# A change to a kernel

A Trainium2 kernel in raw Bass. Each change is traced through the code before it is run; then its result is given, and at the end why.

## The inputs

From the reference program:

~~~python
D_MODEL = 1024
BATCH = 1
SEQ = 256
DEPTH = 1
ATTN_HEADS = 8
ATTN_KV_GROUPS = 2
HEAD_DIM = 64
IDX_HEADS = 4
IDX_DIM = 64
TOPK_MAX = 256
Q_BLOCK = 128
NUM_BUCKETS = 32
MAX_DISTANCE = 128
HGRN_HEADS = 4
HGRN_DIM = 128
HGRN_CHUNK = 64
CONV_W = 512
CONV_K = 3
D_FF = 4 * D_MODEL
ATTN_W = ATTN_HEADS * HEAD_DIM
KV_W = ATTN_KV_GROUPS * HEAD_DIM
HGRN_W = HGRN_HEADS * HGRN_DIM
N_BRANCH = 3
EPS = 1e-6
SPLITS = (ATTN_W, KV_W, KV_W,
          IDX_HEADS * IDX_DIM, IDX_DIM, IDX_HEADS,
          HGRN_W, HGRN_W, HGRN_W, HGRN_W,
          CONV_W, CONV_W, CONV_W,
          N_BRANCH * D_MODEL)
D_IN_PROJ = sum(SPLITS)
DEPTH_2 = 2
CHUNK = 64
QBLOCK = 128
H_FOX = 8
H_CHK = 8
N_LEFT_CHUNKS = 8
BAND = (N_LEFT_CHUNKS + 1) * CHUNK
REL_CLIP = 256
N_REL = CHUNK - 1 + REL_CLIP + 1
FORGET_BIAS = 3.0
H_SB = 8
H_MLA = 8
Q_LORA = 384
KV_LORA = 256
NOPE_DIM = 64
ROPE_DIM = 32
V_DIM = 64
ROPE_THETA = 10000.0
D_FF_2 = 4 * D_MODEL
N_EVEN = (DEPTH_2 + 1) // 2
def setup_inputs(seed=0):
    out = dict(first_inputs(seed))
    for name, value in second_inputs(seed + 1).items():
        if name != "x":
            out[name + "_2"] = value
    return out
def setup_inputs(seed=0):
    import zlib
    import numpy as np
    out = dict(_drawn_inputs(seed))
    spreads = {}
    factors = {'q_norm_g': 8.0,
     'k_norm_g': 8.0,
     'hgrn_norm_g': 8.0,
     'ln_mlp_g': 3.003,
     'norm_mix_2': 2.672,
     'rel_bias_2': 4.986,
     'q_norm_2': 8.0,
     'kv_norm_2': 7.033}
    for name, (base, spread) in spreads.items():
        noise = np.random.default_rng([zlib.crc32(name.encode()), seed]).standard_normal(out[name].shape)
        drawn = base * np.exp(spread * noise) if base else spread * noise
        out[name] = __import__('jax').numpy.asarray(drawn.astype(out[name].dtype))
    for name, factor in factors.items():
        out[name] = (out[name] * factor).astype(out[name].dtype)
    return out
~~~

## The kernel

This version passes the check below. Parts that the changes do not touch are left out, as marked.

~~~python
from contextlib import ExitStack
import concourse.bass as bass
import numpy as np
from concourse import mybir
F32 = mybir.dt.float32
F32R = mybir.dt.float32r
I32 = mybir.dt.int32
ALU = mybir.AluOpType
ACT = mybir.ActivationFunctionType
AX = mybir.AxisListType
P = 128
S = 256
TT = S // P
D = 1024
KT = D // P
# ... lines 16 to 25 left out
HB = 32
# ... lines 27 to 69 left out
JOBS, UNITS = plan()
# ... lines 71 to 88 left out
def model(nc, stream, const, small, pos, relb, rb2, gfin, x_in, scratch, out):
    with ExitStack() as ctx:
# ... lines 91 to 93 left out
        def sem(name):
            if name not in sems:
                sems[name] = ctx.enter_context(nc.semaphore(name))
            return sems[name]
# ... lines 98 to 102 left out
        Y = [sb("y_hi", [P, 2, 4, S], F32R), sb("y_lo", [P, 2, 4, S], F32R)]
        Y8 = [y[:].rearrange("p a b c -> p (a b) c") for y in Y]
        cst = sb("cst", [P, N_CONST])
        sml = sb("sml", [P, N_SMALL])
        bm = sb("bm", [P, 8, 3 * P])
# ... lines 108 to 110 left out
        ps = ctx.enter_context(nc.psum_tensor("ps", [P, 8, 512], F32))
        W0, W1, W2, W3 = 4, 5, 6, 7
# ... lines 113 to 120 left out
        def c3(ap, **k):
            return ap.rearrange("p (a b) -> p a b", **k)
        def cs(col, n=P):
            return cst[:, col:col + n]
        hz = c3(area(1024, 0), a=4)
        hqf = c3(area(1024), a=4)
        hin = c3(area(1024), a=TT)
        hE = area(1024)
        hW = area(1024)
# ... lines 130 to 150 left out
        khT = c3(hz.rearrange("p a b -> p (a b)"), a=TT)
        ho = c3(hF, a=TT)
        up_e = cbT.rearrange("p a b -> p (a b)").rearrange("p (a b) -> p a b", a=TT)
        mixed = arena[:, 9 * 1024 + 512:9 * 1024 + 512 + 2048].rearrange("p (a b) -> p a b", a=TT)
# ... lines 155 to 158 left out
        ir0 = c3(hE[:, 0:512], a=4)
        ir1 = c3(hW, a=4)
# ... lines 161 to 163 left out
        y_tok = qraw
# ... lines 165 to 217 left out
        def last_unit(name):
            return JOBS[name]["u0"] + JOBS[name]["n"] - 1
        by_vector = ("fq", "fk", "bq", "bk", "sq", "sk")
        emptied = [n for n in JOBS if JOBS[n]["kind"] in "TF" and not n.startswith("wo") and n not in by_vector]
        count, evac_no = 0, {}
        for n in JOBS:
# ... lines 224 to 226 left out
            elif JOBS[n]["kind"] == "M":
                evac_no[n] = count
                count += NG
        pair_of, c = {}, 0
        for n in JOBS:
            pair_of[n] = c % 2
# ... lines 233 to 238 stand in the diff
        def _(sp):
            for t in range(TT):
                sp.dma_start(x[:, t, :], x_in[t * P:(t + 1) * P, :]).then_inc(sem(f"x_in{t}"), 16)
            sp.dma_start(cst[:, 0:P], const[:, 0:P]).then_inc(sem("id_in"), 16)
# ... lines 243 to 252 left out
            for u in range(RAW, JOBS["mlp0"]["u0"] + 60):
                load(u)
            sp.dma_start(Hank2, bass.AP(rb2.tensor, 0, [[1, P], [400, 8], [1, S]])).then_inc(sem("hank"), 16)
            for u in range(JOBS["mlp0"]["u0"] + 60, UNITS):
                load(u)
                if u == JOBS["mlp2"]["u0"] + 30:
# ... lines 259 to 264 left out
        def _(pe):
# ... lines 266 to 271 left out
            order = [n for n in JOBS]
            pairs = []
            for n in order:
                k = JOBS[n]["kind"]
# ... lines 276 to 282 left out
                    pairs += [((n, 0), None), ((n, 1), None)]
            idx = {n: i for i, (n, _) in enumerate(pairs)}
            def pair_free(key):
                i = idx[key]
# ... lines 287 to 293 stand in the diff
                    j["bank"] = pair_free(name)
                pe.wait_ge(sem("lo_done"), u + 1)
                b = j["bank"]
                if j["kind"] == "F":
                    o = ps[:, b + k // 2, (k % 2) * S:(k % 2 + 1) * S]
# ... lines 299 to 304 stand in the diff
                    kts = range(k * j["kpu"], min((k + 1) * j["kpu"], j["nkt"]))
                    for t in range(TT):
                        for kt in kts:
                            c = (kt - kts[0]) * w
# ... lines 309 to 314 stand in the diff
                return hT[0][:, kt, c], hT[1][:, kt, c]
            def y_of(slot):
                def f(kt, t):
                    c = slice(t * P, (t + 1) * P)
                    return Y[0][:, slot, kt, c], Y[1][:, slot, kt, c]
                return f
            def tr(o, i, n=P):
                return pe.transpose(o, i, cst[0:n, C_ID:C_ID + n])
            def turn_x(i, half):
                for b in (2 * half, 2 * half + 1):
                    for t in range(TT):
                        if b == 2 * half:
                            pe.wait_ge(sem("x_ok"), 4 * (i - 1) + TT * half + t + 1)
                        for k in (2 * b, 2 * b + 1):
# ... lines 329 to 334 stand in the diff
                for b in range(4):
                    for k in (2 * b, 2 * b + 1):
                        for t in range(TT):
                            m = tr(ps[:, W0 + b, (k % 2) * S + t * P:(k % 2) * S + (t + 1) * P],
# ... lines 339 to 342 left out
            def att_logits(a, n, q, k):
                t, h = divmod(n, 8)
# ... lines 345 to 348 left out
                pe.matmul(ps[:, W0 + n % 2, 0:w], q(h, t), k(h, w), start=True, stop=True).then_inc(sem("att_qk"), 1)
            def att_turn(a, n):
# ... lines 351 to 355 left out
                for kt in range(t + 1):
                    m = tr(ps[:, W2, kt * P:(kt + 1) * P], Pb[:, n % 2, kt * P:(kt + 1) * P])
                m.then_inc(sem("att_tr"), 1)
            def att_values(a, n, v):
                t, h = divmod(n, 8)
# ... lines 361 to 368 left out
            def att_step(a, n, q, k, v):
                if n == 0:
                    att_logits(a, 0, q, k)
                if n < 15:
                    att_logits(a, n + 1, q, k)
                att_turn(a, n)
                if n >= 1:
                    att_values(a, n - 1, v)
                if n == 15:
                    att_values(a, 15, v)
            def tok_to_feat(src):
                for b in range(2):
                    for k in (2 * b, 2 * b + 1):
                        for t in range(TT):
                            m = tr(ps[:, W0 + b, (k % 2) * S + t * P:(k % 2) * S + (t + 1) * P],
# ... lines 384 to 394 left out
            def hgrn(hd, stage):
                if stage == 0:
                    pe.wait_ge(sem("hg_f"), 1)
                    for t in range(TT):
                        c = slice(t * P, (t + 1) * P)
                        m = pe.matmul(ps[:, W0, c], c3(hW, a=4)[:, hd, c], c3(hF, a=4)[:, hd, c],
                                      start=True, stop=True)
                    m.then_inc(sem("hg_a"), 1)
                    for t in range(TT):
                        c = slice(t * P, (t + 1) * P)
                        m = tr(ps[:, W1, c], c3(hX, a=4)[:, hd, c])
                    m.then_inc(sem("hg_kt"), 1)
                elif stage == 1:
                    pe.wait_ge(sem("hg_i4"), hd + 1)
                    pe.wait_ge(sem("hg_ktc"), hd + 1)
                    for t in range(TT):
                        m = pe.matmul(ps[:, W2 if t == 0 else W1, :], khT[:, t, hd * P:(hd + 1) * P], i4[:, t, :],
                                      start=True, stop=True)
                        m.then_inc(sem("hg_u"), 1)
                else:
                    pe.wait_ge(sem("hg_am"), hd + 1)
                    if hd >= 1:
                        pe.wait_ge(sem("hg_oc"), hd)
                    for t in range(TT):
                        o = ps[:, W3, t * P:(t + 1) * P]
                        m = pe.matmul(o, hA[:, t, :], hin[:, t, hd * P:(hd + 1) * P], start=True, stop=True)
                        for b in range(P // HB):
                            n = t * (P // HB) + b
                            if n == 0:
                                continue
                            pe.wait_ge(sem("hg_s"), 7 * hd + n)
                            m = pe.matmul(ps[b * HB:(b + 1) * HB, W3, t * P:(t + 1) * P],
                                          c3(hE, a=4)[:, hd, n * HB:(n + 1) * HB], hS[:, n, :],
                                          start=False, stop=True, skip_group_check=True)
                    m.then_inc(sem("hg_o"), 1)
            seq = []
            for name in ("aq", "akv", "iqk", "hf", "hq", "hi", "cc", "ch", "cb", "hg"):
                seq += [(name, k, h_all) for k in range(JOBS[name]["n"])]
            for b, slot in ((2, 0), (1, 1), (0, 0)):
                for nm, X in ((f"g{b}0", h_all), (f"g{b}1", h_all), (f"u{b}0", y_of(slot)), (f"u{b}1", y_of(slot))):
                    seq += [(nm, k, X) for k in range(JOBS[nm]["n"])]
# ... lines 436 to 442 stand in the diff
                    pe.matmul(ps[0:8, W0, 0:384], stat[0:32, 232:240], cst[0:32, C_OH:C_OH + 384],
                              start=True, stop=True).then_inc(sem("t5_ps"), 1)
                if u == 9:
                    pe.wait_ge(sem("qk_n"), 1)
                    pe.wait_ge(sem("t5_row"), 1)
                    for t in range(TT):
                        m = tr(ps[:, W0, t * P:(t + 1) * P], kvw[:, t, 0:P])
                    for j in range(4):
                        for t in range(TT):
                            m = tr(ps[:, W1 + j // 2, (j % 2) * S + t * P:(j % 2) * S + (t + 1) * P],
                                   qraw[:, t, j * P:(j + 1) * P])
                    m.then_inc(sem("qk_tr"), 1)
                if u == 10:
                    pe.wait_ge(sem("evac"), evac_no["iqk"] + 1)
                    pe.wait_ge(sem("qk_T"), 1)
                    for t in range(TT):
                        w = P * (t + 1)
                        for h in range(4):
                            g = slice(64 * (h % 2), 64 * (h % 2) + 64)
                            o = ps[:, (W2 if t == 0 else W0) + h % 2, (h // 2) * w:(h // 2 + 1) * w]
                            m = pe.matmul(o, iqk[g, h // 2, t * P:(t + 1) * P], iqk[g, 2, 0:w], start=True, stop=True)
                        m.then_inc(sem("idx"), 1)
                if u == 22:
                    pe.wait_ge(sem("hank"), 16)
                    pe.wait_ge(sem("idx_r"), 2)
                    for g in range(4):
                        pe.matmul(ps[:, W0 + g, :], cs(C_FLIP), Hank[:, 2 * g:2 * g + 2, :],
                                  start=True, stop=True).then_inc(sem("bm_ps"), 1)
                if 24 <= u < 40:
# ... lines 472 to 498 stand in the diff
            def mlp(i):
                base = JOBS[f"mlp{i}"]["u0"]
                def up(g, u):
                    b = pair_free((f"mlp{i}", g))
                    for k in range(4):
                        pe.wait_ge(sem("lo_done"), u + k + 1)
                        o = ps[:, b + k // 2, (k % 2) * S:(k % 2 + 1) * S]
                        for kt in range(KT):
                            if g == 0 and k == 0 and kt % 2 == 0:
                                pe.wait_ge(sem("n_lo"), 4 * (2 * i + 1) + kt // 2 + 1)
                            m = three(o, wsl(u + k, kt * P, (kt + 1) * P), h_all(kt), kt == 0, kt == KT - 1)
                        m.then_inc(sem("used"), 1)
                def down(g, u):
                    pe.wait_ge(sem("m_lo"), NG * i + g + 1)
                    for k in range(4):
                        pe.wait_ge(sem("lo_done"), u + k + 1)
                        half = k // 2
                        for t in range(TT):
                            for q in range(2):
                                kt = 2 * (k % 2) + q
                                m = three(ps[:, W0 + TT * half + t, :], y_of(g % 2)(kt, t),
# ... lines 520 to 533 left out
            def out_unit(name, k):
                j = JOBS[name]
                u = j["u0"] + k
                kh, half, q = k // 4, (k // 2) % 2, k % 2
                if k in (0, 2):
                    j[half] = pair_free((name, half))
                pe.wait_ge(sem("lo_done"), u + 1)
                for t in range(TT):
                    for kk in range(2):
                        kt = 2 * q + kk
                        m = three(ps[:, j[half] + t, :], y_of(kh)(kt, t), wsl(u, kk * 512, (kk + 1) * 512),
# ... lines 545 to 552 left out
            def spread_rs(i):
                pe.wait_ge(sem("n_rs"), i)
                pe.wait_ge(sem("n_lo"), 8 * i + 4)
                for t in range(TT):
                    m = pe.matmul(ps[:, W3, t * P:(t + 1) * P], rs[:, t:t + 1].to_broadcast([P, P]), cs(C_ID),
# ... lines 558 to 566 left out
            seq = [(n, k) for n in ("fq", "fa", "fk", "fv", "bq", "bk", "bv") for k in range(JOBS[n]["n"])]
            for u, (name, k) in enumerate(seq):
                unit(name, k, h_all, 2 if u == 0 else None)
                if u == 1:
                    spread_rs(1)
                if u == 5:
                    pe.wait_ge(sem("fx_n"), 1)
                    pe.matmul(ps[:, W0, 0:8], cs(C_TRI), fa[:, 0, :], start=True, stop=True)
                    pe.matmul(ps[:, W0, 8:16], cs(C_ONE), fa[:, 0, :], start=True, stop=False)
                    pe.matmul(ps[:, W0, 8:16], cs(C_TRI), fa[:, 1, :], start=False, stop=True).then_inc(sem("fx_cn"), 1)
                for h in range(2 * (u - 6), 2 * (u - 5)) if 6 <= u < 10 else ():
# ... lines 578 to 580 left out
                    pe.matmul(ps[:, b, 0:S], fa[:, 0, h:h + 1].to_broadcast([P, P]), cst[:, C_TRI:C_TRI + S],
                              start=True, stop=True)
                    pe.matmul(ps[:, b, P:S], fa[:, 1, h:h + 1].to_broadcast([P, P]), cs(C_TRI),
                              start=False, stop=True, skip_group_check=True).then_inc(sem("fx_bc"), 1)
                if u == 11:
                    pe.wait_ge(sem("fx_bm"), 8)
                    pe.wait_ge(sem("hank"), 32)
                    for g in range(4):
                        pe.matmul(ps[:, W0 + g, :], cs(C_FLIP), Hank2[:, 2 * g:2 * g + 2, :],
# ... lines 590 to 658 left out
            for u, (name, k) in enumerate(seq):
                if name == "uq0" and k == 0:
                    pe.wait_ge(sem("la_lo"), 1)
                X = {"uq0": lat(0, 3), "uq1": lat(0, 3), "kn": lat(1, 2), "vn": lat(1, 2)}.get(name, h_all)
# ... lines 663 to 701 left out
        def _(act):
# ... lines 703 to 707 left out
            def hi(u):
# ... lines 709 to 713 left out
                act.activation(whi[:, u % RING, :], raw[:, u % RAW, :], ACT.Copy).then_inc(sem("hi_done"), 1)
            def evac(name, dst, func=ACT.Copy, scale=1.0, wait=None, rows=None):
                j = JOBS[name]
                b = 2 * pair_of[name]
                act.wait_ge(sem("used"), last_unit(name) + 1)
# ... lines 719 to 725 left out
                if rows is not None:
# ... lines 727 to 731 left out
            def hi_x(i, b):
                act.wait_ge(sem("n_tr"), 4 * i + b + 1)
                for k in (2 * b, 2 * b + 1):
                    m = act.activation(hT[0][:, k, :], ps[:, W0 + b, (k % 2) * S:(k % 2 + 1) * S], ACT.Copy,
                                       scale=sml[:, GAIN[i] + k:GAIN[i] + k + 1])
                m.then_inc(sem("n_hi"), 1)
            def squares(i, half):
                for t in range(TT):
                    c = TT * half + t
                    act.wait_ge(sem("x_ok"), 4 * (i - 1) + c + 1)
                    act.activation(junk, x[:, t, half * 512:(half + 1) * 512], ACT.Square,
                                   accum_out=ss[:, c:c + 1]).then_inc(sem("n_ss"), 1)
                    act.wait_ge(sem("n_ss"), TT + 4 * (i - 1) + c + 1)
            def norm(i, half):
                hi_x(i, 2 * half)
                hi_x(i, 2 * half + 1)
                squares(i, half)
# ... lines 749 to 752 left out
            def att_step(a, n):
                def exps(n):
                    N = 16 * a + n
                    w = P * (n // 8 + 1)
                    act.wait_ge(sem("att_nmx"), N + 1)
                    if n >= 2:
                        act.wait_ge(sem("att_tr"), N - 1)
                    act.activation(Pb[:, n % 2, 0:w], Lb[:, n % 2, 0:w], ACT.Exp, bias=nmx[:, n:n + 1],
                                   accum_out=sums[:, n:n + 1]).then_inc(sem("att_exp"), 1)
                def copy(n):
                    N = 16 * a + n
                    w = P * (n // 8 + 1)
                    act.wait_ge(sem("att_tr"), N + 1)
                    if n >= 2:
                        act.wait_ge(sem("att_pv"), N - 1)
                    act.activation(PTb[:, n % 2, 0:w], ps[:, W2, 0:w], ACT.Copy).then_inc(sem("att_ptc"), 1)
                exps(n)
                if n >= 1:
                    copy(n - 1)
                if n == 15:
                    copy(15)
            def y_hi(no, slot):
                act.wait_ge(sem("y_tr"), no + 1)
                for b in range(2):
                    m = act.activation(Y[0][:, slot, 2 * b:2 * b + 2, :], ps[:, W0 + b, :], ACT.Copy)
                m.then_inc(sem("y_hi"), 1)
# ... lines 779 to 790 left out
            L1 = {
                "aq": (qraw, ACT.Copy, 1.0, ()), "akv": (kvw, ACT.Copy, 1.0, ()), "iqk": (iqk, ACT.Copy, 1.0, ()),
                "hf": (hz, ACT.Copy, 1.0, ()), "hq": (hqf, ACT.Copy, 1.0, ()),
                "hi": (hin, ACT.Copy, 1.0, ()), "cc": (ccT, ACT.Copy, 1.0, ()), "ch": (chT, ACT.Copy, 1.0, ()),
                "cb": (cbT, ACT.Copy, 1.0, ()), "hg": (hgt, ACT.Copy, 1.0, ()),
            }
            for i, b in enumerate((2, 1, 0)):
                for half in range(2):
                    w = (("bm_ps", 4),) if i == 0 else (("mixed", 2 * i),)
                    L1[f"g{b}{half}"] = (gate[:, :, half * 512:(half + 1) * 512], ACT.Exp, -1.0, w)
                    no = 2 * i + half
# ... lines 802 to 809 stand in the diff
                        g = L1[ends[u]][0]
                        act.wait_ge(sem("evac"), evac_no[ends[u]] + 1)
                        link(act.activation(g, g, ACT.Ln, bias=bias1))
                        act.activation(g, g, ACT.Exp, scale=-1.0).then_inc(sem("g_ok"), 1)
                if u == 3:
                    act.wait_ge(sem("t5_ps"), 1)
                    act.activation(t5_row, ps[0:8, W0, 0:384], ACT.Copy).then_inc(sem("t5_row"), 1)
# ... lines 817 to 823 left out
                if u == 9:
                    act.wait_ge(sem("qk_tr"), 1)
                    act.activation(kTd, ps[:, W0, 0:S], ACT.Copy, scale=sml[:, G_K:G_K + 1])
                    act.activation(qTd, ps[:, W1:W1 + 2, :].rearrange("p a (b c) -> p (a b) c", b=2), ACT.Copy,
                                   scale=g8).then_inc(sem("qk_T"), 1)
                if u == 10:
                    for t in range(TT):
                        act.wait_ge(sem("idx"), t + 1)
# ... lines 832 to 853 stand in the diff
                                       ps[:, W1, 0:S].rearrange("p (a b) -> p a b", a=TT),
                                       ACT.Copy).then_inc(sem("hg_ktc"), 1)
                    if stage == 2:
                        act.wait_ge(sem("hg_o"), hd + 1)
# ... lines 858 to 880 stand in the diff
            def mlp(i):
                base = JOBS[f"mlp{i}"]["u0"]
                def up(g, u):
# ... lines 884 to 912 left out
            ends = {last_unit(n): n for n in L2}
            base = JOBS["fq"]["u0"]
            for u in range(25):
# ... lines 916 to 922 left out
                if 13 <= u < 25:
                    for n in range((u - 13) * 4 // 3, (u - 12) * 4 // 3):
                        att_step(1, n)
            y_hi(2, 0)
            for n in range(16):
                if n % 4 == 0:
                    hi(base + 25 + n // 4 + LEAD)
                att_step(2, n)
# ... lines 931 to 937 left out
            base = JOBS["sq"]["u0"]
            L3 = {"cq": cqt, "ckv": ckt, "sv": sv, "uq0": qtk[:, :, 0:512], "uq1": qtk[:, :, 512:768],
                  "kn": knt, "vn": vnt}
            ends = {last_unit(n): n for n in L3}
            n3 = JOBS["wob"]["u0"] - base
# ... lines 943 to 947 left out
            def sb_second(h):
                act.wait_ge(sem("sb_r"), h + 1)
                act.activation(sbt[:, h % 2, :], ps[:, W0 + h % 2, 0:384], ACT.Exp).then_inc(sem("sb_a"), 1)
                if h % 2:
                    act.wait_ge(sem("sb_v"), h + 1)
                    act.activation(Y[0][:, 0, h // 2, :], ps[:, W2 + (h // 2) % 2, 0:S],
                                   ACT.Copy).then_inc(sem("sb_hi"), 1)
# ... lines 955 to 977 left out
            for c, (dst, scale) in enumerate(((qTm, 96.0 ** -0.5), (qTm, 96.0 ** -0.5), (kTm, 1.0), (kTm, 1.0))):
                act.wait_ge(sem("ml_tr"), c + 1)
                h = 4 * (c % 2)
                act.activation(dst[0:96, h:h + 4, :], ps[0:96, W2:W2 + 2, :].rearrange("p a (b c) -> p (a b) c", b=2),
                               ACT.Copy, scale=scale).then_inc(sem("ml_T"), 1)
# ... lines 983 to 994 left out
        def _(pool):
# ... lines 996 to 1001 left out
            for hd in range(4):
                for t in range(TT):
                    if hd >= 1:
                        pool.wait_ge(sem("hg_u"), TT * hd)
# ... lines 1006 to 1010 left out
        def _(dve):
# ... lines 1012 to 1016 left out
            def lo(u):
# ... lines 1018 to 1020 left out
                dve.tensor_tensor(wlo[:, u % RING, :], raw[:, u % RAW, :], whi[:, u % RING, :].bitcast(F32),
                                  ALU.subtract).then_inc(sem("lo_done"), 1)
# ... lines 1023 to 1033 left out
            def lo_x(i, b):
                dve.wait_ge(sem("n_hi"), 4 * i + b + 1)
                for k in (2 * b, 2 * b + 1):
                    m = dve.scalar_tensor_tensor(hT[1][:, k, :], ps[:, W0 + b, (k % 2) * S:(k % 2 + 1) * S],
                                                 sml[:, GAIN[i] + k:GAIN[i] + k + 1],
                                                 hT[0][:, k, :].bitcast(F32), ALU.mult, ALU.subtract)
# ... lines 1040 to 1051 left out
            def evac_v(name, dst, scale):
                dve.wait_ge(sem("used"), last_unit(name) + 1)
                b = 2 * pair_of[name]
                dve.scalar_tensor_tensor(dst, ps[:, b:b + 2, :].rearrange("p a (b c) -> p (a b) c", b=2), scale,
                                         rsB.unsqueeze(1).to_broadcast([P, 4, S]), ALU.mult,
# ... lines 1057 to 1060 left out
            def att_step(a, n, bias):
                t, h = divmod(n, 8)
                N = 16 * a + n
                w = P * (t + 1)
                dve.wait_ge(sem("att_qk"), N + 1)
                if n >= 2:
                    dve.wait_ge(sem("att_exp"), N - 1)
                link(dve.tensor_tensor_reduce(Lb[:, n % 2, 0:w], ps[:, W0 + n % 2, 0:w], bias(h, t), 1.0, -3e38,
                                              ALU.add, ALU.max, mx[:, n:n + 1]))
                dve.tensor_scalar(nmx[:, n:n + 1], mx[:, n:n + 1], -1.0, None, ALU.mult).then_inc(sem("att_nmx"), 1)
            def att_close(a, t, y):
                N = 16 * a + 8 * t
                dve.wait_ge(sem("att_exp"), N + 8)
                link(dve.reciprocal(rsum[:, 8 * t:8 * t + 8], sums[:, 8 * t:8 * t + 8]))
                dve.wait_ge(sem("att_pv"), N + 8)
                i = dve.tensor_tensor(y[:, t, :].rearrange("p (a b) -> p a b", a=8),
                                      ps[:, W3, :].rearrange("p (a b) -> p a b", a=8),
                                      rsum[:, 8 * t:8 * t + 8].unsqueeze(2).to_broadcast([P, 8, 64]), ALU.mult)
                i.then_inc(sem("att_on"), 1)
            def y_lo(no, slot):
                dve.wait_ge(sem("y_hi"), no + 1)
                for b in range(2):
                    m = dve.tensor_tensor(Y[1][:, slot, 2 * b:2 * b + 2, :], ps[:, W0 + b, :].rearrange("p (a b) -> p a b", a=2),
                                          Y[0][:, slot, 2 * b:2 * b + 2, :].bitcast(F32), ALU.subtract)
# ... lines 1085 to 1103 left out
            def conv_tap(ct):
                c = ccT[:, ct, :]
                acc = chT[:, ct, :]
                w = sml[:, G_CONV + 3 * ct:G_CONV + 3 * ct + 3]
                link(dve.tensor_tensor(c, c, acc, ALU.mult))
                link(dve.tensor_scalar(acc, c, w[:, 2:3], None, ALU.mult))
                link(dve.scalar_tensor_tensor(acc[:, 1:S], c[:, 0:S - 1], w[:, 1:2], acc[:, 1:S], ALU.mult, ALU.add))
                link(dve.scalar_tensor_tensor(acc[:, 2:S], c[:, 0:S - 2], w[:, 0:1], acc[:, 2:S], ALU.mult, ALU.add))
                m = dve.tensor_tensor(cv_y[:, ct, :], cbT[:, ct, :], acc, ALU.mult)
                if ct == 3:
                    m.then_inc(sem("cv_y"), 1)
                else:
                    link(m)
            def flat(v):
                return v.rearrange("p a b -> p (a b)")
            def mix(no):
                half = no % 2
                m = mixed[:, :, half * 512:(half + 1) * 512]
                g = gate[:, :, half * 512:(half + 1) * 512]
                name = f"u{2 - no // 2}{half}"
                dve.wait_ge(sem("g_ok"), no + 1)
                dve.wait_ge(sem("evac"), evac_no[name] + 1)
                if no < 2:
                    dve.tensor_tensor(m, up_e, g, ALU.mult).then_inc(sem("mixed"), 1)
# ... lines 1128 to 1134 stand in the diff
                    link(dve.tensor_tensor(hE, flat(qraw), flat(qraw), ALU.mult))
                    link(dve.tensor_reduce(st20[:, 0:16], c3(hE, a=16), AX.X, ALU.add))
                    e4 = hE[:, 0:256].rearrange("p (a b c) -> p a b c", a=TT, b=2)
                    k4 = kvw[:, :, 0:P].rearrange("p a (b c) -> p a b c", b=2)
                    link(dve.tensor_tensor(e4, k4, k4, ALU.mult))
                    link(dve.tensor_reduce(st20[:, 16:20], c3(hE[:, 0:256], a=4), AX.X, ALU.add))
                    dve.tensor_scalar(nt20, st20, 1.0 / 64, EPS, ALU.mult, ALU.add).then_inc(sem("qk_v"), 1)
                if u == 8:
                    dve.wait_ge(sem("qk_r"), 1)
                    refine(rs20, nt20, st20)
                    q16 = flat(qraw).rearrange("p (a b) -> p a b", a=16)
                    dve.tensor_tensor(q16, q16, rs20[:, 0:16].unsqueeze(2).to_broadcast([P, 16, 64]), ALU.mult)
                    k4 = kvw[:, :, 0:P].rearrange("p a (b c) -> p a b c", b=2)
                    r4 = rs20[:, 16:20].rearrange("p (a b) -> p a b", a=TT).unsqueeze(3).to_broadcast([P, TT, 2, 64])
# ... lines 1149 to 1167 left out
                if u == 22:
                    for g in range(4):
                        dve.wait_ge(sem("bm_ps"), g + 1)
                        b2 = ps[:, W0 + g, :].rearrange("p (a b) -> p a b", a=2)
                        dve.tensor_tensor(bm[:, 2 * g:2 * g + 2, 0:P], b2[:, :, P:S],
                                          imask[:, 0:P].unsqueeze(1).to_broadcast([P, 2, P]), ALU.add)
                        m = dve.tensor_tensor(bm[:, 2 * g:2 * g + 2, P:3 * P], b2,
# ... lines 1175 to 1215 stand in the diff
                            dve.wait_ge(sem("hg_o"), hd)
                        for t in range(TT):
                            m = dve.copy_predicated(hA[:, t, :], cs(C_BD).bitcast(I32), ps[:, W0, t * P:(t + 1) * P])
                        m.then_inc(sem("hg_am"), 1)
                    if stage == 1:
                        for n in range(7):
                            b = W2 if n < 4 else W1
                            if n % 4 == 0:
                                dve.wait_ge(sem("hg_u"), TT * hd + n // 4 + 1)
                            src = ps[:, b, (n % 4) * P:(n % 4 + 1) * P]
                            if n == 0:
                                m = dve.tensor_copy(hS[:, 1, :], src)
                            else:
                                m = dve.scalar_tensor_tensor(hS[:, n + 1, :], hS[:, n, :], hdT[:, 8 * hd + n:8 * hd + n + 1],
# ... lines 1230 to 1240 stand in the diff
                    dve.tensor_scalar(nt20[:, 0:8], st20[:, 0:8], 1.0 / P, EPS, ALU.mult, ALU.add).then_inc(sem("hg_v"), 1)
                if u == 48:
# ... lines 1243 to 1262 stand in the diff
                if u == 62:
# ... lines 1264 to 1275 stand in the diff
                        dve.wait_ge(sem("acc"), 2 * r + half + 1)
                    else:
                        dve.wait_ge(sem("used"), last + 1)
                    v = x[:, t, half * 512:(half + 1) * 512]
                    if rows:
                        m = dve.scalar_tensor_tensor(v, ps[:, bank + t, :], rs[:, t:t + 1], v, ALU.mult, ALU.add)
                    else:
                        m = dve.tensor_tensor(v, v, ps[:, bank + t, :], ALU.add)
# ... lines 1284 to 1289 stand in the diff
                    lo_x(1, 0)
                    lo_x(1, 1)
            residual(0, 1, 2 * pair_of["wo1"], last_unit("wo1"))
            lo_x(1, 2)
            lo_x(1, 3)
            stats(1)
            def mlp(i):
                base = JOBS[f"mlp{i}"]["u0"]
                def up(g):
# ... lines 1299 to 1305 left out
                    dve.tensor_tensor(Y[1][:, g % 2, :, :], c3(sqr, a=4), Y[0][:, g % 2, :, :].bitcast(F32),
                                      ALU.subtract).then_inc(sem("m_lo"), 1)
                g = 0
                for k in range(NG * 8):
# ... lines 1310 to 1315 left out
                    elif k == NG * 8 - 3:
                        residual(2 * i + 1, 0, W0, base + k, True)
# ... lines 1318 to 1326 left out
            base = JOBS["fq"]["u0"]
            causal = (cs(C_CM), cst[:, C_Z:C_Z + S])
            chunked = (cs(C_CK), cst[:, C_Z2:C_Z2 + S])
            for u in range(25):
# ... lines 1331 to 1335 left out
                if u == 4:
                    dve.wait_ge(sem("evac"), evac_no["fa"] + 1)
                    link(dve.tensor_tensor(fa, fa, sml[:, G_BF:G_BF + 8].unsqueeze(1).to_broadcast([P, TT, 8]), ALU.add))
                    f = flat(fa)
# ... lines 1340 to 1342 left out
                if u == 5:
                    dve.wait_ge(sem("fx_cn"), 1)
                    link(dve.tensor_copy(cnq, ps[:, W0, 0:16]))
                for h in range(2 * (u - 6), 2 * (u - 5)) if 6 <= u < 10 else ():
                    b = W1 + h % 2
                    dve.wait_ge(sem("fx_bc"), h + 1)
                    dve.scalar_tensor_tensor(bm[:, h, 0:P], ps[:, b, 0:P], cnq[:, h:h + 1], causal[0],
                                             ALU.subtract, ALU.add)
                    dve.scalar_tensor_tensor(bm[:, h, P:3 * P], ps[:, b, 0:S], cnq[:, 8 + h:9 + h], causal[1],
                                             ALU.subtract, ALU.add).then_inc(sem("fx_bm"), 1)
                if u == 11:
                    dve.wait_ge(sem("fx_bm"), 8)
                    for g in range(4):
                        dve.wait_ge(sem("bm_ps"), 4 + g + 1)
                        b2 = ps[:, W0 + g, :].rearrange("p (a b) -> p a b", a=2)
                        dve.tensor_tensor(bm2[:, 2 * g:2 * g + 2, 0:P], b2[:, :, P:S],
                                          chunked[0].unsqueeze(1).to_broadcast([P, 2, P]), ALU.add)
                        m = dve.tensor_tensor(bm2[:, 2 * g:2 * g + 2, P:3 * P], b2,
                                              chunked[1].unsqueeze(1).to_broadcast([P, 2, S]), ALU.add)
                    m.then_inc(sem("bm_ok"), 1)
                    dve.wait_ge(sem("bm_ok"), 2)
                if 13 <= u < 25:
                    for n in range((u - 13) * 4 // 3, (u - 12) * 4 // 3):
                        att_step(1, n, lambda h, t: bm[:, h, 0:P] if t == 0 else bm[:, h, P:3 * P])
                        if n == 9:
                            att_close(1, 0, y2)
            att_close(1, 1, y2)
            y_lo(2, 0)
            for n in range(16):
                if n % 4 == 0:
                    lo(base + 25 + n // 4 + LEAD)
                att_step(2, n, lambda h, t: bm2[:, h, 0:P] if t == 0 else bm2[:, h, P:3 * P])
                if n == 9:
                    att_close(2, 0, y2)
            att_close(2, 1, y2)
            y_lo(3, 1)
            def close_out(name, r):
                p0, u0 = 2 * pair_of[name], JOBS[name]["u0"]
# ... lines 1381 to 1395 left out
            def sb_first(h):
# ... lines 1397 to 1399 left out
                dve.tensor_scalar(sbt[:, h % 2, :], ps[:, W0 + h % 2, 0:384], 30.0, None, ALU.min).then_inc(sem("sb_m"), 1)
# ... lines 1401 to 1404 left out
            def sb_split(p):
                dve.wait_ge(sem("sb_hi"), p + 1)
                dve.tensor_tensor(Y[1][:, 0, p, :], ps[:, W2 + p % 2, 0:S], Y[0][:, 0, p, :].bitcast(F32),
                                  ALU.subtract).then_inc(sem("sb_lo"), 1)
# ... lines 1409 to 1622 left out
~~~

## The check

Each version is built for the chip and then run in the instruction-level simulator with its race detector on. The run must end, and the outputs must be finite and agree with the reference within bounds. A version can fail by a data race, a semaphore race, a deadlock, NaN or inf, wrong values, a read of memory that it has not written, or a refusal by the build. The simulator fills memory that was never written with NaN and refuses most reads of bytes that still belong to an earlier tile.

## Change 1, to the kernel above

~~~diff
--- before.py
+++ after.py
@@ -233,6 +233,9 @@
             c += {"M": NG, "O": 2}.get(JOBS[n]["kind"], 1)
         la_at = [(2 * pair_of["cq"] + k // 2, (k % 2) * S) for k in range(3)]
         la_at += [(2 * pair_of["ckv"], k * S) for k in range(2)]
+        def mixed_at(kt):
+            return (kt + 4) % KT
+        MIX_LAST = last_unit("u01")
         NORMS = ("n_mix", "n_mlp0", "n_ab", "n_mlp1", "n_cd", "n_mlp2")
         GAIN = (G_MIX, G_MLP, G_N2, G_M2, G_N2 + 8, G_M2 + 8)
         @block.sync
@@ -287,7 +290,7 @@
                 if i >= 2 and pairs[i - 2][1] is not None:
                     pe.wait_ge(sem(pairs[i - 2][1][0]), pairs[i - 2][1][1])
                 return 2 * (i % 2)
-            def unit(name, k, X, after=None):
+            def unit(name, k, X, after=None, mid=None):
                 j = JOBS[name]
                 u = j["u0"] + k
                 if k == 0:
@@ -299,6 +302,8 @@
                     for kt in range(KT):
                         if after is not None and kt % 2 == 0:
                             pe.wait_ge(sem("n_lo"), 4 * after + kt // 2 + 1)
+                        if mid is not None and kt == KT // 2:
+                            mid()
                         m = three(o, wsl(u, kt * P, (kt + 1) * P), X(kt), kt == 0, kt == KT - 1)
                 else:
                     w = j["cols"]
@@ -309,6 +314,8 @@
                             m = three(ps[:, b + t, 0:w], X(kt, t), wsl(u, c, c + w), kt == 0, kt == j["nkt"] - 1)
                         if name in ("wo0", "wo1") and k == j["n"] - 1 and t == 0:
                             m.then_inc(sem("acc"), 1)
+                        if mid is not None and t == 0:
+                            mid()
                 m.then_inc(sem("used"), 1)
             def h_all(kt, t=None):
                 c = slice(0, S) if t is None else slice(t * P, (t + 1) * P)
@@ -329,6 +336,14 @@
                             m = tr(ps[:, W0 + b, (k % 2) * S + t * P:(k % 2) * S + (t + 1) * P],
                                    x[:, t, k * P:(k + 1) * P])
                     m.then_inc(sem("n_tr"), 1)
+            def turn_mixed(half):
+                pe.wait_ge(sem("mixed"), 5 + half)
+                for b in (2 * half, 2 * half + 1):
+                    for k in (2 * b, 2 * b + 1):
+                        for t in range(TT):
+                            m = tr(ps[:, W0 + b, (k % 2) * S + t * P:(k % 2) * S + (t + 1) * P],
+                                   mixed[:, t, k * P:(k + 1) * P])
+                    m.then_inc(sem("mx_tr"), 1)
             def norm(i):
                 for t in range(TT):
                     pe.wait_ge(sem("n_x"), TT * i + t + 1)
@@ -436,7 +451,7 @@
             for u, (name, k, X) in enumerate(seq):
                 if name in ("u20", "u10", "u00") and k == 0:
                     pe.wait_ge(sem("y_lo"), {"u20": 1, "u10": 3, "u00": 3}[name])
-                unit(name, k, X)
+                unit(name, k, X, mid=(lambda: turn_mixed(0)) if u == MIX_LAST else None)
                 if u == 3:
                     pe.wait_ge(sem("c_in"), 16)
                     pe.wait_ge(sem("relb_in"), 16)
@@ -472,27 +487,23 @@
                     if u == 24:
                         pe.wait_ge(sem("bm_ok"), 1)
                     att_step(0, u - 24, dsa_q, dsa_k, dsa_v)
-                if 42 <= u < 54:
-                    if u == 42:
+                if 40 <= u < 52:
+                    if u == 40:
                         pe.wait_ge(sem("att_on"), 2)
-                    hgrn((u - 42) // 3, (u - 42) % 3)
-                if u == 54:
+                    hgrn((u - 40) // 3, (u - 40) % 3)
+                if u == 52:
                     tok_to_feat(y_tok)
-                if u == 57:
+                if u == 55:
                     pe.wait_ge(sem("hg_y"), 1)
                     pe.wait_ge(sem("y_lo"), 2)
                     tok_to_feat(ho)
-            pe.wait_ge(sem("mixed"), 6)
-            for b in range(4):
-                for k in (2 * b, 2 * b + 1):
-                    for t in range(TT):
-                        m = tr(ps[:, W0 + b, (k % 2) * S + t * P:(k % 2) * S + (t + 1) * P],
-                               mixed[:, t, k * P:(k + 1) * P])
-                m.then_inc(sem("mx_tr"), 1)
-            pe.wait_ge(sem("mx_lo"), 4)
             for name in ("wo0", "wo1"):
                 for k in range(4):
-                    unit(name, k, lambda kt, t: (Y8[0][:, kt, t * P:(t + 1) * P], Y8[1][:, kt, t * P:(t + 1) * P]))
+                    if name == "wo0" and k % 2 == 0:
+                        pe.wait_ge(sem("mx_lo"), k + 2)
+                    unit(name, k, lambda kt, t: (Y8[0][:, mixed_at(kt), t * P:(t + 1) * P],
+                                                    Y8[1][:, mixed_at(kt), t * P:(t + 1) * P]),
+                         mid=(lambda: turn_mixed(1)) if (name, k) == ("wo0", 1) else None)
                     if name == "wo1" and k == 0:
                         turn_x(1, 0)
             turn_x(1, 1)
@@ -802,8 +813,16 @@
                     w = (("cv_y", 1),) if no == 0 else (("mixed", no),)
                     L1[f"u{b}{half}"] = (up_e, ACT.Copy, 1.0, w)
             ends = {last_unit(n): n for n in L1}
+            def hi_mixed(b):
+                act.wait_ge(sem("mx_tr"), b + 1)
+                act.activation(Y8[0][:, mixed_at(2 * b):mixed_at(2 * b) + 2, :], ps[:, W0 + b, :], ACT.Copy).then_inc(sem("mx_hi"), 1)
             for u in range(JOBS["wo0"]["u0"]):
+                if 24 <= u < 40:
+                    att_step(0, u - 24)
                 hi(u + LEAD)
+                if u == MIX_LAST:
+                    hi_mixed(0)
+                    hi_mixed(1)
                 if u in ends:
                     evac(ends[u], *L1[ends[u]])
                     if ends[u][0] == "g":
@@ -832,22 +851,22 @@
                         b, w = (W2, P) if t == 0 else (W0, S)
                         act.activation((ir0 if t == 0 else ir1).rearrange("p (a b) c -> p a (b c)", a=2),
                                        ps[:, b:b + 2, 0:2 * w], ACT.Relu).then_inc(sem("idx_r"), 1)
-                if 24 <= u < 40:
-                    att_step(0, u - 24)
-                if u == 40:
+                if u == 27:
                     act.wait_ge(sem("hg_e1"), 1)
                     link(act.activation(hE, hE, ACT.Exp))
                     act.activation(hE, hE, ACT.Ln, bias=bias1).then_inc(sem("hg_ln"), 1)
-                if u == 41:
+                if u == 33:
                     act.wait_ge(sem("hg_c"), 1)
                     link(act.activation(hz, hz, ACT.Exp, scale=-1.0))
                     act.activation(hF, hW, ACT.Exp, scale=-1.0)
+                if u == 34:
                     link(act.activation(hdT, c3(hE, a=32)[:, :, HB - 1], ACT.Exp, scale=-1.0))
                     link(act.activation(hW, hW, ACT.Exp))
+                if u == 35:
                     act.activation(hE, hE, ACT.Exp, scale=-1.0)
                     act.activation(hX, hX, ACT.Exp, scale=-1.0).then_inc(sem("hg_e2"), 1)
-                if 42 <= u < 54:
-                    hd, stage = divmod(u - 42, 3)
+                if 40 <= u < 52:
+                    hd, stage = divmod(u - 40, 3)
                     if stage == 0:
                         act.wait_ge(sem("hg_kt"), hd + 1)
                         act.activation(khT[:, :, hd * P:(hd + 1) * P],
@@ -858,23 +877,23 @@
                         act.activation(o_all[:, :, hd * P:(hd + 1) * P],
                                        ps[:, W3, 0:S].rearrange("p (a b) -> p a b", a=TT),
                                        ACT.Copy).then_inc(sem("hg_oc"), 1)
-                if u == 54:
+                if u == 52:
                     link(act.activation(hE, hgt.rearrange("p a b -> p (a b)"), ACT.Exp, scale=-1.0))
                     link(act.activation(hE, hE, ACT.Ln, bias=bias1))
                     act.activation(hE, hE, ACT.Exp, scale=-1.0).then_inc(sem("hg_sg"), 1)
                     rsqrt(rs20[:, 0:8], nt20[:, 0:8], "hg_v", 1, "hg_r")
-                if u == 54:
+                if u == 52:
                     y_hi(0, 0)
-                if u == 57:
+                if u == 55:
                     y_hi(1, 1)
-                if u == 44:
+                if u == 42:
                     act.wait_ge(sem("cv_y"), 1)
                     act.activation(Y[0][:, 0, :, :], cv_y, ACT.Copy).then_inc(sem("cv_hi"), 1)
-            for b in range(4):
-                act.wait_ge(sem("mx_tr"), b + 1)
-                act.activation(Y8[0][:, 2 * b:2 * b + 2, :], ps[:, W0 + b, :], ACT.Copy).then_inc(sem("mx_hi"), 1)
             for u in range(JOBS["wo0"]["u0"], JOBS["mlp0"]["u0"]):
                 hi(u + LEAD)
+                if u == JOBS["wo0"]["u0"] + 1:
+                    hi_mixed(2)
+                    hi_mixed(3)
                 if u == JOBS["wo1"]["u0"]:
                     norm(1, 0)
             norm(1, 1)
@@ -1128,7 +1147,18 @@
                 else:
                     link(dve.tensor_tensor(up_t, up_e, g, ALU.mult))
                     dve.tensor_tensor(m, m, up_t, ALU.add).then_inc(sem("mixed"), 1)
+            def lo_mixed(b):
+                dve.wait_ge(sem("mx_hi"), b + 1)
+                dve.tensor_tensor(Y8[1][:, mixed_at(2 * b):mixed_at(2 * b) + 2, :], ps[:, W0 + b, :].rearrange("p (a b) -> p a b", a=2),
+                                  Y8[0][:, mixed_at(2 * b):mixed_at(2 * b) + 2, :].bitcast(F32), ALU.subtract).then_inc(sem("mx_lo"), 1)
+            c32 = c3(hE, a=32)
             for u in range(JOBS["wo0"]["u0"]):
+                if 24 <= u < 40:
+                    att_step(0, u - 24, lambda h, t: bm[:, h, 0:P] if t == 0 else bm[:, h, P:3 * P])
+                    if u == 33:
+                        att_close(0, 0, y_tok)
+                if u == 40:
+                    att_close(0, 1, y_tok)
                 lo(u + LEAD)
                 if u == 7:
                     dve.wait_ge(sem("evac"), evac_no["akv"] + 1)
@@ -1175,41 +1205,40 @@
                                               imask[:, P:3 * P].unsqueeze(1).to_broadcast([P, 2, S]), ALU.add)
                     m.then_inc(sem("bm_ok"), 1)
                     dve.wait_ge(sem("bm_ok"), 1)
-                if 24 <= u < 40:
-                    att_step(0, u - 24, lambda h, t: bm[:, h, 0:P] if t == 0 else bm[:, h, P:3 * P])
-                    if u == 33:
-                        att_close(0, 0, y_tok)
-                if u in (34, 36, 38, 40):
-                    if u == 34:
+                if 38 <= u < 42:
+                    if u == 38:
                         dve.wait_ge(sem("evac"), evac_no["cb"] + 1)
-                    conv_tap((u - 34) // 2)
-                if u == 39:
+                    conv_tap(u - 38)
+                if u == 26:
                     dve.wait_ge(sem("evac"), evac_no["hq"] + 1)
                     dve.tensor_scalar(hE, flat(hz), -1.0, 30.0, ALU.mult, ALU.min).then_inc(sem("hg_e1"), 1)
-                if u == 40:
-                    att_close(0, 1, y_tok)
+                if u == 28:
                     dve.wait_ge(sem("hg_ln"), 1)
                     link(dve.scalar_tensor_tensor(hW, flat(hz), -1.0, hE, ALU.mult, ALU.max))
+                if u == 29:
+                    dve.tensor_tensor(flat(hz), flat(hz), hW, ALU.add)
+                if u == 30:
                     dve.wait_ge(sem("pl_c"), 1)
-                    dve.tensor_tensor(flat(hz), flat(hz), hW, ALU.add)
                     for hd in range(4):
                         m = dve.tensor_tensor_scan(hE[:, hd * S:(hd + 1) * S], hMask, hW[:, hd * S:(hd + 1) * S], 0.0,
                                                    ALU.mult, ALU.add)
                     link(m)
-                    c32 = c3(hE, a=32)
+                if u == 31:
                     mid = c32[:, :, HB // 2 - 1:HB // 2].to_broadcast([P, 32, HB])
-                    end = c32[:, :, HB - 1:HB].to_broadcast([P, 32, HB])
                     link(dve.tensor_tensor(c3(hW, a=32), c32, mid, ALU.subtract))
                     link(dve.tensor_scalar(hW, hW, 85.0, -85.0, ALU.min, ALU.max))
+                if u == 32:
+                    end = c32[:, :, HB - 1:HB].to_broadcast([P, 32, HB])
                     dve.tensor_tensor(c3(hX, a=32), end, c32, ALU.subtract).then_inc(sem("hg_c"), 1)
-                if u == 41:
+                if u == 36:
                     dve.wait_ge(sem("hg_e2"), 1)
                     dve.tensor_tensor(hF, hF, flat(hqf), ALU.mult)
                     dve.tensor_tensor(hE, hE, flat(hqf), ALU.mult)
+                if u == 37:
                     dve.tensor_tensor(hW, hW, flat(hz), ALU.mult)
                     dve.tensor_tensor(hX, hX, flat(hz), ALU.mult).then_inc(sem("hg_f"), 1)
-                if 42 <= u < 54:
-                    hd, stage = divmod(u - 42, 3)
+                if 40 <= u < 52:
+                    hd, stage = divmod(u - 40, 3)
                     if stage == 0:
                         dve.wait_ge(sem("hg_a"), hd + 1)
                         if hd >= 1:
@@ -1230,11 +1259,11 @@
                                                              src, ALU.mult, ALU.add)
                             m.then_inc(sem("hg_s"), 1)
                             dve.wait_ge(sem("hg_s"), 7 * hd + n + 1)
-                if u == 45:
+                if u == 43:
                     dve.wait_ge(sem("cv_hi"), 1)
                     dve.tensor_tensor(Y[1][:, 0, :, :], cv_y, Y[0][:, 0, :, :].bitcast(F32),
                                       ALU.subtract).then_inc(sem("y_lo"), 1)
-                if u == 53:
+                if u == 51:
                     dve.wait_ge(sem("hg_oc"), 4)
                     link(dve.tensor_tensor(hX, flat(o_all), flat(o_all), ALU.mult))
                     link(dve.tensor_reduce(st20[:, 0:8], c3(hX, a=8), AX.X, ALU.add))
@@ -1243,20 +1272,20 @@
                     mix(0)
                 if u == 50:
                     mix(1)
-                if u == 54:
+                if u == 52:
                     y_lo(0, 0)
                     dve.wait_ge(sem("hg_sg"), 1)
                     link(dve.tensor_tensor(hE, hE, flat(hgt), ALU.mult))
                     dve.wait_ge(sem("hg_r"), 1)
                     refine(rs20[:, 0:8], nt20[:, 0:8], st20[:, 0:8])
-                if u == 55:
+                if u == 53:
                     e8 = c3(hE, a=8)
                     o8 = flat(o_all).rearrange("p (a b) -> p a b", a=8)
                     link(dve.tensor_tensor(e8, e8, sml[:, G_H:G_H + P].unsqueeze(1).to_broadcast([P, 8, P]), ALU.mult))
                     link(dve.tensor_tensor(e8, e8, rs20[:, 0:8].unsqueeze(2).to_broadcast([P, 8, P]), ALU.mult))
-                if u == 56:
+                if u == 54:
                     dve.tensor_tensor(hF, flat(o_all), hE, ALU.mult).then_inc(sem("hg_y"), 1)
-                if u == 57:
+                if u == 55:
                     y_lo(1, 1)
                 if u == 60:
                     mix(2)
@@ -1264,12 +1293,10 @@
                     mix(3)
                 if u == 72:
                     mix(4)
-                if u == 73:
+                if u == MIX_LAST:
+                    lo_mixed(0)
+                    lo_mixed(1)
                     mix(5)
-            for b in range(4):
-                dve.wait_ge(sem("mx_hi"), b + 1)
-                dve.tensor_tensor(Y8[1][:, 2 * b:2 * b + 2, :], ps[:, W0 + b, :].rearrange("p (a b) -> p a b", a=2),
-                                  Y8[0][:, 2 * b:2 * b + 2, :].bitcast(F32), ALU.subtract).then_inc(sem("mx_lo"), 1)
             def residual(r, half, bank, last, rows=False):
                 for t in range(TT):
                     if t == 0:
@@ -1284,6 +1311,9 @@
                     m.then_inc(sem("x_ok"), 1)
             for u in range(JOBS["wo0"]["u0"], JOBS["mlp0"]["u0"]):
                 lo(u + LEAD)
+                if u == JOBS["wo0"]["u0"] + 1:
+                    lo_mixed(2)
+                    lo_mixed(3)
                 if u == last_unit("wo0"):
                     residual(0, 0, 2 * pair_of["wo0"], u)
                 if u == JOBS["wo1"]["u0"]:
~~~

### Trace

1. The hunks, in order.
- Setup: adds `mixed_at(kt) = (kt + 4) % KT` and `MIX_LAST = last_unit("u01")`.
- PE `unit`: adds a `mid` callback, at kt == 4 in the F branch and after t == 0 in the token branch.
- PE `turn_mixed(half)`: transposes to banks W0..W3, waits `mixed`, increments `mx_tr`.
- PE loop: `turn_mixed(0)` inside unit MIX_LAST; hgrn moves from 42..53 to 40..51; `tok_to_feat` moves to 52 and 55; `turn_mixed(1)` goes inside wo0 k = 1; `mx_lo` waits go in wo0; Y8 slots are rotated.
- ACT: attention runs before `hi`; `hi_mixed` is added; HGRN preparation moves to 27, 33, 34, 35; later stages move two earlier.
- DVE: attention runs before `lo`; `lo_mixed` is added; preparation moves to 26, 28..32, 36, 37; the convolution moves to 38..41; later stages move two earlier.

2. Unit numbers. The old mix points (48, 50, 60, 62, 72, 73), with twelve units per branch, fit g20 38..41, g21 42..45, u20 46..47, u21 48..49, g10 50..53, g11 54..57, u10 58..59, u11 60..61, g00 62..65, g01 66..69, u00 70..71, u01 72..73. `plan()` is left out, but these numbers fit every old trigger. MIX_LAST is then 73, and mix(5) keeps its place.

3. Does `mid` disturb the accumulation or the `used` increment? In unit 73 the t = 0 matmuls go to a bank in 0..3, then transposes go to 4 and 5, then t = 1 runs. `m` in `unit` is a separate local and is reassigned by the t = 1 matmuls before `m.then_inc(sem("used"), 1)`. A `first_mm` clears only its own bank, so the open group is safe. Closed.

4. Does `turn_mixed(0)` read finished data? It waits `mixed` at 5, which is mix(4), half 0, columns 0..511. Its k values are 0..3, exactly those columns. mix(5) writes 512..1023 and is covered by the wait at 6 for half 1. Both halves of the count match.

5. Are banks W0 and W1 free at unit 73? Their last readers are `y_hi(1, 1)` and `y_lo(1, 1)`. PE waited `y_lo` at 3 before u10. W2 and W3 were last read by the HGRN state chain on DVE and by the `o_all` copies; those are ordered through `hg_s`, then `hg_oc` at 4, then `hg_y`, which PE awaits at 55. No bank collision follows.

6. Does writing Y8 at unit 73 destroy operands still being read? b = 0 writes slots 4..5 and b = 1 writes 6..7, which are Y slot 1. u00 and u01 read slot 0; slot 1 was read by u10 and u11, units 58..61. The Trainium skill states that matmuls complete in program order, so `mx_tr` at 1 implies those reads ended. b = 2 and 3 write slots 0..3 only after `turn_mixed(1)`, issued after all of u01. The rotation makes the early write legal.

7. Does wo0 read complete halves? Its units take two kt each, as four units over eight kt: k = 0 and 1 use kt 0..3, k = 2 and 3 use 4..7. `pe.wait_ge(sem("mx_lo"), k + 2)` gives 2 at k = 0 and 4 at k = 2. Values 1 and 2 cover b = 0 and 1, hence kt 0..3 at slots 4..7. wo1 follows in order. The weight slice remains in natural kt order, and `mixed_at` is used by both writers and the reader.

8. Is there a cycle at the tail? PE in unit 73 waits `mixed` 5, supplied by DVE at 72. ACT at 73 does `hi`, `hi_mixed(0)`, `hi_mixed(1)`, then the u01 evacuation, which waits `used` 74 and `mixed` 5. DVE does `lo_mixed(0)`, `lo_mixed(1)`, then mix(5), which needs that evacuation. PE finishes unit 73 without waiting for mix(5), waits `mx_lo` 2 at wo0 k = 0, and meets `mixed` 6 only in k = 1. ACT and DVE serve b = 2, 3 at wo0 + 1. wo0 k = 2 waits 4. Every wait points backward.
`turn_x(1, 0)` overwrites W0 and W1 after `mx_lo` 4, so its banks are free.

9. Attention ahead of `hi` and `lo`. At u = 24, ACT needs `att_nmx` 1, DVE needs `att_qk` 1, and PE issues logits 0 after unit 24. Unit 24 needs `lo_done` 25, issued at iteration 24 − LEAD. With the passing prefetch a positive LEAD is implied, though its definition is left out. At u = 39, ACT's copy(15) needs `att_tr` 16 from PE after unit 39, again supplied by an earlier `lo`. At u = 40 `att_close(0, 1, y_tok)` needs `att_pv` 16, also from PE at 39. At u = 33 the close of t = 0 needs `att_pv` 8, issued at u = 32. `bm_ok` was awaited on DVE at 22. No deadlock.

10. HGRN preparation. DVE 26 gives `hg_e1`; ACT 27 gives `hg_ln`; DVE 28 writes hW with a link, 29 updates hz, 30 scans into hE with a link, 31 forms hW, 32 gives `hg_c`. ACT 33 waits it, then changes hz and writes hF. The unlinked hz write at 29 precedes `hg_c` in the strict FIFO, with later linked DVE instructions between them. ACT 34 reads hE into hdT with a link before 35 overwrites hE; the new split keeps that order. `hg_e2` comes last, so hF, hW, hE and hX are complete for DVE 36 and 37. `hg_f` lets PE begin at 40. hq is evacuated at about 17, well before 26.

11. `c32` is now built before the loop; it is only a view of hE. `end` is formed at 32, where it is used. The DVE local `mid` does not touch PE's new parameter. Shapes are unchanged.

12. Can the earlier hF, hW and hX writes hit attention buffers? Formerly hF, hW and hX were written only after `att_close(0, 1)`; now they are written at 28..37, during attention. The allocations of hX, hF, Lb, Pb, PTb, qTd and kTd are in lines left out. hE and hW also hold ir0 and ir1, whose mask result is consumed at 22, before 26. Likewise ccT and chT must now outlive hX's first write, and their placement is left out. No printed line shows an overlap. Pool's wait before `pl_c` is also left out.

13. HGRN body and later. PE at 40 waits `att_on` 2, so all W banks are empty of attention. khT overwrites hz only after `hg_kt`, which follows `hg_f` and the final hz reads. All three engines use u − 40, so the stages stay aligned. cv_y ends at DVE 41; ACT 42 gives `cv_hi`; DVE 43 gives `y_lo` 1; u20 waits it at 46. The u20 evacuation into cbT waits `cv_y`.

14. `y_hi(0, 0)` at 52 overwrites slot 0, read by u20 and u21 at 46..49. It waits for `y_tr` from PE after unit 52, so those reads are complete. `y_lo` 2 is awaited before the second turn at 55, and 3 before u10 at 58. DVE 51 gives `hg_v` and ACT 52 `hg_r`; DVE 54 gives `hg_y` for PE 55. ACT's hE write at 52 follows its `hg_o` 4 wait at 51.

15. Weighing. Nothing printed leads to a race, hang or wrong index. The riskiest new write is `hi_mixed(0)` into Y8 during u01; it is closed by `return (kt + 4) % KT` with `act.wait_ge(sem("mx_tr"), b + 1)`. The remaining doubt is the unseen arena overlap of step 12, which could be a data race or give wrong values. A pass is the forecast.

Verdict before the run: it passes the check (chance of passing: 82 in 100).

### Result

The version passed the check.

## Why change 1 passed

A near version failed with a data race:

~~~text
RaceCondition: Single-core race (core 0)
WRITE(y_hi) without proper synchronization with prior op READ(y_hi) which is PE instruction #1359, but this WRITE is only synchronized with PE instructions through #1357.
Prior Instruction I-2323 :  PE Matmult out=[dt.float32@ps_set+1536:[[4096, 128], [1, 512]]] in=[dt.float32r@wlo_set+1024:[[8192, 128], [1, 512]], dt.float32r@y_hi_set+640:[[2048, 128], [1, 128]]] start_tensor_calc=False stop_tensor_calc=False tile_size=(128, 128) tile_position=(0, 0) 
[cut]
~~~

From that version to this one:

~~~diff
--- before.py
+++ after.py
@@ -234,4 +234,6 @@
         la_at = [(2 * pair_of["cq"] + k // 2, (k % 2) * S) for k in range(3)]
         la_at += [(2 * pair_of["ckv"], k * S) for k in range(2)]
+        def mixed_at(kt):
+            return (kt + 4) % KT
         MIX_LAST = last_unit("u01")
         NORMS = ("n_mix", "n_mlp0", "n_ab", "n_mlp1", "n_cd", "n_mlp2")
@@ -500,5 +502,6 @@
                     if name == "wo0" and k % 2 == 0:
                         pe.wait_ge(sem("mx_lo"), k + 2)
-                    unit(name, k, lambda kt, t: (Y8[0][:, kt, t * P:(t + 1) * P], Y8[1][:, kt, t * P:(t + 1) * P]),
+                    unit(name, k, lambda kt, t: (Y8[0][:, mixed_at(kt), t * P:(t + 1) * P],
+                                                    Y8[1][:, mixed_at(kt), t * P:(t + 1) * P]),
                          mid=(lambda: turn_mixed(1)) if (name, k) == ("wo0", 1) else None)
                     if name == "wo1" and k == 0:
@@ -813,5 +816,5 @@
             def hi_mixed(b):
                 act.wait_ge(sem("mx_tr"), b + 1)
-                act.activation(Y8[0][:, 2 * b:2 * b + 2, :], ps[:, W0 + b, :], ACT.Copy).then_inc(sem("mx_hi"), 1)
+                act.activation(Y8[0][:, mixed_at(2 * b):mixed_at(2 * b) + 2, :], ps[:, W0 + b, :], ACT.Copy).then_inc(sem("mx_hi"), 1)
             for u in range(JOBS["wo0"]["u0"]):
                 if 24 <= u < 40:
@@ -1147,6 +1150,6 @@
             def lo_mixed(b):
                 dve.wait_ge(sem("mx_hi"), b + 1)
-                dve.tensor_tensor(Y8[1][:, 2 * b:2 * b + 2, :], ps[:, W0 + b, :].rearrange("p (a b) -> p a b", a=2),
-                                  Y8[0][:, 2 * b:2 * b + 2, :].bitcast(F32), ALU.subtract).then_inc(sem("mx_lo"), 1)
+                dve.tensor_tensor(Y8[1][:, mixed_at(2 * b):mixed_at(2 * b) + 2, :], ps[:, W0 + b, :].rearrange("p (a b) -> p a b", a=2),
+                                  Y8[0][:, mixed_at(2 * b):mixed_at(2 * b) + 2, :].bitcast(F32), ALU.subtract).then_inc(sem("mx_lo"), 1)
             c32 = c3(hE, a=32)
             for u in range(JOBS["wo0"]["u0"]):
~~~

The easiest break is the early write of the mixed halves into Y8. `turn_mixed(0)` runs inside unit 73, after its t = 0 matmuls. ACT needs only `mx_tr` to write, while PE still owes the t = 1 matmuls of u01, which read Y slot 0.

The near version wrote `Y8[0][:, 2 * b:2 * b + 2, :]`, so b = 1 wrote kt 2 and 3 of slot 0. The message's read at `y_hi_set+640` is 2 * 256 + 128: slot 0, kt 2, t = 1. Its output at 1536 is bank 3, and `wlo_set+1024` in a ring row of 8192 is ring slot 1, as 73 % 8 gives. The write was ordered only through PE #1357, and the read is #1359. The message does not name the write's instruction; `hi_mixed(1)` is likely.

`return (kt + 4) % KT` sends b = 0 and 1 to Y8 4..7, slot 1, last read by u10 and u11. b = 2 and 3 take 0..3 only after `turn_mixed(1)`, issued behind all of u01. The same mapping stands in `hi_mixed`, `lo_mixed` and the wo0/wo1 reads, so the values agree. The deciding rule, that an overwrite must be ordered after every earlier read, comes from the message; that matmuls complete in program order comes from the Trainium skill.

On a chip. No chip run of this version is shown, and a pass in the simulator leaves that open.

The trace in hindsight. The forecast was right. Step 6 decided it: the early writes land in slot 1, read last by u10 and u11, while u01 reads slot 0. Steps 7 and 8 closed the reader's mapping and the tail waits. The twelve units per branch and unit 73 of step 2 were inferred with `plan()` left out; the message's ring slot 1 is consistent with 73. LEAD in step 9, the hq evacuation at about 17 in step 10, and the mask's use of ir0 and ir1 in step 12 rested on left-out lines. The pass settles, for the simulator, the arena-overlap and `pl_c` doubts of step 12.

To carry over. When a transpose and its evacuation are moved inside a matmul unit, check which slots the unit's remaining matmuls still read, and check that any slot rotation is applied alike by the hi writer, the lo writer and the reader.
